# Expert loop: the gated activation is split into high and low fp32r parts before its transposition, with the buffers, PSUM banks and semaphores of that path rearranged

A Trainium2 kernel in raw Bass, reviewed for correctness before it was run.

## The reference

~~~python
import math
import jax
import jax.numpy as jnp
from jax import lax
import numpy as np
D_MODEL = 1024
BATCH = 1
SEQ = 256
DEPTH = 2
MEM_LEN = 256
EPS = 1e-6
MIX_WIDTH = D_MODEL
GROUP_WIDTH = MIX_WIDTH // 4
GLA_HEADS = 4
GLA_DV = GROUP_WIDTH // GLA_HEADS
GLA_DK = GLA_DV // 2
GLA_RANK = 16
GLA_TAU = 16.0
GLA_CHUNK = 64
POOL_WINDOWS = (2, 4, 8, 16)
POOL_GROUPS = len(POOL_WINDOWS)
POOL_CG = GROUP_WIDTH // POOL_GROUPS
DSA_HEADS = 4
DSA_DH = GROUP_WIDTH // DSA_HEADS
IDX_HEADS = 8
IDX_DIM = 32
DSA_TOPK_MAX = 256
DSA_QBLOCK = 128
SGU_GROUPS = 4
SGU_CHUNK = 128
SGU_CG = GROUP_WIDTH // SGU_GROUPS
REL_BUCKETS = 32
REL_MAX_DIST = 128
XA_HEADS = 4
XA_DH = 64
D_FF = 2816
N_EXPERTS = 8
TOP_K = 2
D_FF_EXPERT = 3584
IN_SPLITS = (
    GLA_HEADS * GLA_DK, GLA_HEADS * GLA_DK, GROUP_WIDTH, GROUP_WIDTH, GLA_RANK,
    GROUP_WIDTH,
    GROUP_WIDTH, GROUP_WIDTH, GROUP_WIDTH, IDX_HEADS * IDX_DIM, IDX_DIM, IDX_HEADS,
    2 * GROUP_WIDTH,
)
IN_WIDTH = sum(IN_SPLITS)
kernel_name = 'hybrid_parallel_group_block'
F32 = jnp.float32
def rmsnorm(x, g):
    xf = x.astype(F32)
    y = xf * lax.rsqrt(jnp.mean(xf * xf, axis=-1, keepdims=True) + EPS)
    return (y * g.astype(F32)).astype(x.dtype)
def split_cols(z, sizes):
    outs, off = [], 0
    for s in sizes:
        outs.append(z[..., off:off + s])
        off += s
    return outs
def rel_bucket(dist):
    n = jnp.maximum(dist, 0)
    max_exact = REL_BUCKETS // 2
    nf = jnp.maximum(n, 1).astype(F32)
    large = max_exact + (jnp.log(nf / max_exact) / math.log(REL_MAX_DIST / max_exact)
                         * (REL_BUCKETS - max_exact)).astype(jnp.int32)
    large = jnp.minimum(large, REL_BUCKETS - 1)
    return jnp.where(n < max_exact, n, large)
def gla_mixer(q, k, v, g_out, a_low, wa2, ba, norm_g):
    B, T, _ = q.shape
    C = GLA_CHUNK
    N = T // C
    logit = (a_low @ wa2 + ba).astype(F32)
    log_a = jax.nn.log_sigmoid(logit) / GLA_TAU
    def heads(t, d):
        return t.reshape(B, N, C, GLA_HEADS, d).transpose(0, 3, 1, 2, 4).astype(F32)
    qh = heads(q, GLA_DK) * (GLA_DK ** -0.5)
    kh = heads(k, GLA_DK)
    vh = heads(v, GLA_DV)
    b = jnp.cumsum(heads(log_a, GLA_DK), axis=3)
    q_t = qh * jnp.exp(b)
    k_t = kh * jnp.exp(-b)
    causal = jnp.tril(jnp.ones((C, C), dtype=bool))
    att = jnp.where(causal, jnp.einsum('bhnik,bhnjk->bhnij', q_t, k_t), 0.0)
    o_intra = jnp.einsum('bhnij,bhnjv->bhniv', att, vh)
    b_last = b[:, :, :, -1:, :]
    chunk_kv = jnp.einsum('bhnck,bhncv->bhnkv', kh * jnp.exp(b_last - b), vh)
    decay = jnp.exp(b_last[:, :, :, 0, :])
    def step(S, inp):
        dec_n, kv_n = inp
        return S * dec_n[..., None] + kv_n, S
    S0 = jnp.zeros((B, GLA_HEADS, GLA_DK, GLA_DV), F32)
    _, S_start = lax.scan(step, S0, (jnp.moveaxis(decay, 2, 0), jnp.moveaxis(chunk_kv, 2, 0)))
    S_start = jnp.moveaxis(S_start, 0, 2)
    o = o_intra + jnp.einsum('bhnck,bhnkv->bhncv', q_t, S_start)
    o = o * lax.rsqrt(jnp.mean(o * o, axis=-1, keepdims=True) + EPS)
    o = o.transpose(0, 2, 3, 1, 4).reshape(B, T, GLA_HEADS * GLA_DV) * norm_g.astype(F32)
    return (o * jax.nn.silu(g_out.astype(F32))).astype(q.dtype)
def pool_mixer(u, w, b, scale):
    B, T, _ = u.shape
    uf = u.astype(F32)
    csum = jnp.concatenate([jnp.zeros((B, 1, GROUP_WIDTH), F32), jnp.cumsum(uf, axis=1)], axis=1)
    tpos = jnp.arange(T)
    outs = []
    for gi, win in enumerate(POOL_WINDOWS):
        c = csum[:, :, gi * POOL_CG:(gi + 1) * POOL_CG]
        hi = c[:, 1:]
        lo = jnp.pad(c[:, :T + 1 - win], ((0, 0), (win - 1, 0), (0, 0)))
        cnt = jnp.minimum(tpos + 1, win).astype(F32)[None, :, None]
        outs.append((hi - lo) / cnt - uf[:, :, gi * POOL_CG:(gi + 1) * POOL_CG])
    p = jnp.stack(outs, axis=2)
    y = jnp.einsum('btgc,gcd->btgd', p, w.astype(F32)) + b.astype(F32)
    return (y.reshape(B, T, GROUP_WIDTH) * scale.astype(F32)).astype(u.dtype)
def dsa_mixer(q, k, v, qi, ki, wi, rel_bias):
    B, T, _ = q.shape
    topk = min(DSA_TOPK_MAX, T // 4)
    n_blk = T // DSA_QBLOCK
    qh = q.reshape(B, T, DSA_HEADS, DSA_DH)
    kh = k.reshape(B, T, DSA_HEADS, DSA_DH)
    vh = v.reshape(B, T, DSA_HEADS, DSA_DH)
    qih = qi.reshape(B, T, IDX_HEADS, IDX_DIM)
    kif = ki.astype(F32)
    w_idx = wi.astype(F32) * (IDX_HEADS ** -0.5)
    spos = jnp.arange(T)
    gather = jax.vmap(lambda arr, idx: arr[idx])
    def block(blk):
        t0 = blk * DSA_QBLOCK
        tpos = t0 + jnp.arange(DSA_QBLOCK)
        q_b = lax.dynamic_slice_in_dim(qh, t0, DSA_QBLOCK, axis=1).astype(F32)
        qi_b = lax.dynamic_slice_in_dim(qih, t0, DSA_QBLOCK, axis=1).astype(F32)
        w_b = lax.dynamic_slice_in_dim(w_idx, t0, DSA_QBLOCK, axis=1)
        dots = jnp.einsum('bqhd,bsd->bqsh', qi_b, kif) * (IDX_DIM ** -0.5)
        score = jnp.einsum('bqsh,bqh->bqs', jax.nn.relu(dots), w_b)
        visible = spos[None, :] <= tpos[:, None]
        score = jnp.where(visible[None], score, -jnp.inf)
        _, sel = lax.top_k(score, topk)
        k_sel = gather(kh, sel).astype(F32)
        v_sel = gather(vh, sel).astype(F32)
        dist = tpos[None, :, None] - sel
        bias = rel_bias[rel_bucket(dist)].astype(F32)
        logits = jnp.einsum('bqhd,bqkhd->bqkh', q_b, k_sel) * (DSA_DH ** -0.5) + bias
        logits = jnp.where((dist >= 0)[..., None], logits, -jnp.inf)
        p = jax.nn.softmax(logits, axis=2)
        return jnp.einsum('bqkh,bqkhd->bqhd', p, v_sel).astype(q.dtype)
    out = lax.map(block, jnp.arange(n_blk))
    return out.transpose(1, 0, 2, 3, 4).reshape(B, T, DSA_HEADS * DSA_DH)
def sgu_mixer(zuv, ln_g, ln_b, w_s, b_s):
    B, T, _ = zuv.shape
    z = jax.nn.gelu(zuv.astype(F32))
    u, v = z[..., :GROUP_WIDTH], z[..., GROUP_WIDTH:]
    mu = jnp.mean(v, axis=-1, keepdims=True)
    var = jnp.mean(jnp.square(v - mu), axis=-1, keepdims=True)
    vn = (v - mu) * lax.rsqrt(var + EPS) * ln_g.astype(F32) + ln_b.astype(F32)
    vn = vn.reshape(B, T // SGU_CHUNK, SGU_CHUNK, SGU_GROUPS, SGU_CG)
    ws = w_s.astype(F32) * jnp.tril(jnp.ones((SGU_CHUNK, SGU_CHUNK), F32))
    mixed = jnp.einsum('gts,bnsgc->bntgc', ws, vn) + b_s.astype(F32).T[None, None, :, :, None]
    return (u * mixed.reshape(B, T, GROUP_WIDTH)).astype(zuv.dtype)
def hybrid_mixer(hn, w_in, gla_wa2, gla_ba, gla_norm, pool_w, pool_b, pool_scale,
                 sgu_ln_g, sgu_ln_b, sgu_w, sgu_b, w_out, rel_bias):
    z = hn @ w_in
    (a_q, a_k, a_v, a_g, a_lr, b_u, c_q, c_k, c_v, c_qi, c_ki, c_wi, d_uv) = split_cols(z, IN_SPLITS)
    o_a = gla_mixer(a_q, a_k, a_v, a_g, a_lr, gla_wa2, gla_ba, gla_norm)
    o_b = pool_mixer(b_u, pool_w, pool_b, pool_scale)
    o_c = dsa_mixer(c_q, c_k, c_v, c_qi, c_ki, c_wi, rel_bias)
    o_d = sgu_mixer(d_uv, sgu_ln_g, sgu_ln_b, sgu_w, sgu_b)
    return jnp.concatenate([o_a, o_b, o_c, o_d], axis=-1) @ w_out
def cross_attn(hn, mem, norm_mem, wq, wkv, wo):
    B, T, _ = hn.shape
    q = (hn @ wq).reshape(B, T, XA_HEADS, XA_DH).astype(F32)
    kv = rmsnorm(mem, norm_mem) @ wkv
    M = mem.shape[1]
    k = kv[..., :XA_HEADS * XA_DH].reshape(B, M, XA_HEADS, XA_DH).astype(F32)
    v = kv[..., XA_HEADS * XA_DH:].reshape(B, M, XA_HEADS, XA_DH).astype(F32)
    p = jax.nn.softmax(jnp.einsum('bthd,bmhd->bhtm', q, k) * (XA_DH ** -0.5), axis=-1)
    o = jnp.einsum('bhtm,bmhd->bthd', p, v).reshape(B, T, XA_HEADS * XA_DH).astype(hn.dtype)
    return o @ wo
def swiglu(h, w1, w3, w2):
    return (jax.nn.silu(h @ w1) * (h @ w3)) @ w2
def moe_swiglu(h, router, w1, w3, w2):
    logits = (h @ router).astype(F32)
    top_v, top_i = lax.top_k(logits, TOP_K)
    gates = jax.nn.softmax(top_v, axis=-1)
    dense_gate = jnp.sum(jax.nn.one_hot(top_i, N_EXPERTS, dtype=F32) * gates[..., None], axis=-2)
    y = jnp.zeros(h.shape, F32)
    for e in range(N_EXPERTS):
        y = y + swiglu(h, w1[e], w3[e], w2[e]).astype(F32) * dense_gate[..., e:e + 1]
    return y.astype(h.dtype)
def setup_inputs(seed: int = 0) -> dict:
    key = jax.random.key(seed)
    ks = jax.random.split(key, 30)
    n_dense = (DEPTH + 1) // 2
    n_moe = DEPTH // 2
    def nrm(k, shape, fan_in):
        return jax.random.normal(k, shape, F32) * (fan_in ** -0.5)
    def gain(k, shape):
        return 1.0 + 0.05 * jax.random.normal(k, shape, F32)
    def small(k, shape):
        return 0.02 * jax.random.normal(k, shape, F32)
    return {
        'x': jax.random.normal(ks[0], (BATCH, SEQ, D_MODEL), F32),
        'mem': jax.random.normal(ks[1], (BATCH, MEM_LEN, D_MODEL), F32),
        'rel_bias': 0.5 * jax.random.normal(ks[2], (REL_BUCKETS, DSA_HEADS), F32),
        'final_norm': gain(ks[3], (D_MODEL,)),
        'norm_mix': gain(ks[4], (DEPTH, D_MODEL)),
        'w_in': nrm(ks[5], (DEPTH, D_MODEL, IN_WIDTH), D_MODEL),
        'gla_wa2': nrm(ks[6], (DEPTH, GLA_RANK, GLA_HEADS * GLA_DK), GLA_RANK),
        'gla_ba': small(ks[7], (DEPTH, GLA_HEADS * GLA_DK)),
        'gla_norm': gain(ks[8], (DEPTH, GROUP_WIDTH)),
        'pool_w': nrm(ks[9], (DEPTH, POOL_GROUPS, POOL_CG, POOL_CG), POOL_CG),
        'pool_b': small(ks[10], (DEPTH, POOL_GROUPS, POOL_CG)),
        'pool_scale': gain(ks[11], (DEPTH, GROUP_WIDTH)),
        'sgu_ln_g': gain(ks[12], (DEPTH, GROUP_WIDTH)),
        'sgu_ln_b': small(ks[13], (DEPTH, GROUP_WIDTH)),
        'sgu_w': nrm(ks[14], (DEPTH, SGU_GROUPS, SGU_CHUNK, SGU_CHUNK), SGU_CHUNK),
        'sgu_b': gain(ks[15], (DEPTH, SGU_GROUPS, SGU_CHUNK)),
        'w_out': nrm(ks[16], (DEPTH, MIX_WIDTH, D_MODEL), MIX_WIDTH),
        'norm_xa': gain(ks[17], (DEPTH, D_MODEL)),
        'norm_mem': gain(ks[18], (DEPTH, D_MODEL)),
        'xa_wq': nrm(ks[19], (DEPTH, D_MODEL, XA_HEADS * XA_DH), D_MODEL),
        'xa_wkv': nrm(ks[20], (DEPTH, D_MODEL, 2 * XA_HEADS * XA_DH), D_MODEL),
        'xa_wo': nrm(ks[21], (DEPTH, XA_HEADS * XA_DH, D_MODEL), XA_HEADS * XA_DH),
        'norm_ffn': gain(ks[22], (DEPTH, D_MODEL)),
        'ffn_w1': nrm(ks[23], (n_dense, D_MODEL, D_FF), D_MODEL),
        'ffn_w3': nrm(ks[24], (n_dense, D_MODEL, D_FF), D_MODEL),
        'ffn_w2': nrm(ks[25], (n_dense, D_FF, D_MODEL), D_FF),
        'router': nrm(ks[26], (n_moe, D_MODEL, N_EXPERTS), D_MODEL),
        'moe_w1': nrm(ks[27], (n_moe, N_EXPERTS, D_MODEL, D_FF_EXPERT), D_MODEL),
        'moe_w3': nrm(ks[28], (n_moe, N_EXPERTS, D_MODEL, D_FF_EXPERT), D_MODEL),
        'moe_w2': nrm(ks[29], (n_moe, N_EXPERTS, D_FF_EXPERT, D_MODEL), D_FF_EXPERT),
    }
def reference(x, mem, rel_bias, final_norm, norm_mix, w_in, gla_wa2, gla_ba, gla_norm,
              pool_w, pool_b, pool_scale, sgu_ln_g, sgu_ln_b, sgu_w, sgu_b, w_out,
              norm_xa, norm_mem, xa_wq, xa_wkv, xa_wo, norm_ffn,
              ffn_w1, ffn_w3, ffn_w2, router, moe_w1, moe_w3, moe_w2):
    h = x
    for i in range(DEPTH):
        h = h + hybrid_mixer(rmsnorm(h, norm_mix[i]), w_in[i], gla_wa2[i], gla_ba[i], gla_norm[i],
                             pool_w[i], pool_b[i], pool_scale[i], sgu_ln_g[i], sgu_ln_b[i],
                             sgu_w[i], sgu_b[i], w_out[i], rel_bias)
        h = h + cross_attn(rmsnorm(h, norm_xa[i]), mem, norm_mem[i], xa_wq[i], xa_wkv[i], xa_wo[i])
        hn = rmsnorm(h, norm_ffn[i])
        j = i // 2
        if i % 2 == 0:
            h = h + swiglu(hn, ffn_w1[j], ffn_w3[j], ffn_w2[j])
        else:
            h = h + moe_swiglu(hn, router[j], moe_w1[j], moe_w3[j], moe_w2[j])
    return rmsnorm(h, final_norm)
_drawn_inputs = setup_inputs
def setup_inputs(seed=0):
    import zlib
    import numpy as np
    out = dict(_drawn_inputs(seed))
    spreads = {}
    factors = {'gla_ba': 3.495, 'sgu_ln_b': 2.947, 'norm_xa': 3.422, 'norm_mem': 2.668}
    for name, (base, spread) in spreads.items():
        noise = np.random.default_rng([zlib.crc32(name.encode()), seed]).standard_normal(out[name].shape)
        drawn = base * np.exp(spread * noise) if base else spread * noise
        out[name] = jnp.asarray(drawn.astype(out[name].dtype))
    for name, factor in factors.items():
        out[name] = (out[name] * factor).astype(out[name].dtype)
    return out
~~~

## The kernel before

This version passed the check below.

Parts that the change does not touch are left out, as marked.

~~~python
import math
from contextlib import ExitStack
import numpy as np
import concourse.bass as bass
from concourse import mybir
P = 128
F32 = mybir.dt.float32
F32R = mybir.dt.float32r
I32 = mybir.dt.int32
U8 = mybir.dt.uint8
ALU = mybir.AluOpType
ACT = mybir.ActivationFunctionType
AX = mybir.AxisListType.X
SEQ, D, DEPTH, MEM = 256, 1024, 2, 256
TT = SEQ // P
KT = D // P
GW = 256
EPS = 1e-6
HEADS = 4
GLA_DK, GLA_DV, GLA_RANK, CHUNK = 32, 64, 16, 64
IDX_HEADS, IDX_DIM, TOPK = 8, 32, 64
DH = 64
WINDOWS = (2, 4, 8, 16)
PAD = 16
N_EXP, FE, FF = 8, 3584, 2816
BUCKETS, MAX_DIST = 32, 128
IN_W = 2616
RING = 7
LAYER_TURNS = 5
JOB_TURNS = 3
FC = 512
NCH = FE // FC
MAX_JOBS = N_EXP + 3
PIECE, NB = 1024, 4
QP = 4096 // PIECE
JOB_UNITS = [(1, 0), (3, 0)] + [x for c in range(1, NCH) for x in ((1, c), (3, c), (2, c - 1))] + [(2, NCH - 1)]
UNIT_OF = {x: u for u, x in enumerate(JOB_UNITS)}
JOB_PIECES = QP * len(JOB_UNITS)
FFN_TILES = (4, 3, 3, 3, 3, 3, 3)
FFN_PIECES = [x for f in range(FF // P) for x in ((1, f), (3, f), (2, f - 1)) if x[1] >= 0] + [(2, FF // P - 1)]
FFN_EARLY = 2
FFN_WHERE = [(c, k, n) for c, n in enumerate(FFN_TILES) for k in range(n)]
def after(unit):
    return QP * UNIT_OF[unit] + QP - 1 + NB
NEG, MARK, HALF = -3.0e38, -3.4e38, -3.2e38
C_AQ, C_AV, C_AG, C_LR, C_BU = 0, 256, 512, 768, 784
C_CQ, C_CK, C_CV, C_QI, C_KI, C_WI, C_UV = 1040, 1296, 1552, 1808, 2064, 2096, 2104
IN_UNITS = ((C_QI, C_UV), (0, 512), (C_AG, C_BU), (C_CQ, C_CV), (C_CV, C_QI), (C_BU, C_CQ), (C_UV, IN_W))
U_QI, U_A, U_AG, U_CQ, U_CV, U_BU, U_UV = range(7)
U_WKV, U_WOUT, U_WQ, U_WO = 0, 1, 5, 6
WOUT_ORDER = (1, 0, 3, 2)
R_MIX, R_XA, R_MEM, R_FFN, R_BA, R_PB, R_PS, R_SB, N_ROWS = 0, 8, 16, 24, 32, 33, 35, 37, 41
CONST = {}
_at = 0
for _name, _w in (("ident", P), ("vis", 256), ("reset", 256), ("bd", 256), ("tril", P), ("inv", 512),
                  ("before", P), ("ones", P), ("iota", P), ("eidx", 8), ("erev", 8)):
    CONST[_name] = (_at, _at + _w)
    _at += _w
CONST_W = _at
def shape_constants():
# ... lines 61 to 63 left out
    def put(name, v):
        c[:, CONST[name][0]:CONST[name][1]] = v
    put("ident", np.eye(P))
    put("vis", np.where(s[None, :] <= P + r[:, None], 0.0, NEG))
    put("reset", np.where(s % CHUNK == 0, 0.0, 1.0)[None, :])
# ... lines 69 to 80 left out
    gla = np.ascontiguousarray(np.tile(gla[:, None, :], (1, HEADS, 1)).reshape(P, HEADS * P)).astype(np.float32)
# ... lines 82 to 90 left out
def build(nc, A, out):
    ctx = ExitStack()
    with ctx:
        def sb(name, shape, dt=F32):
            return ctx.enter_context(nc.sbuf_tensor(name, shape, dt))
        def sem(name):
            return ctx.enter_context(nc.semaphore(name))
# ... lines 98 to 119 left out
        to_mem = nc.sbuf_base - base
        memT = sb("memT", [P, KT, MEM])
        stretch = nc.sbuf_base - base
        def over(name, shape):
            n = 4 * int(np.prod(shape[1:]))
            assert over.at + n <= over.end
            t = nc.alloc_sbuf_tensor_at(name, shape, F32R, offset=base + over.at, align_bytes=32)
            over.at += n
            return t
        over.at, over.end = 0, stretch
        w_hi, w_lo = over("w_hi", [P, NB, PIECE]), over("w_lo", [P, NB, PIECE])
        xg_hi, xg_lo = over("xg_hi", [P, KT, P]), over("xg_lo", [P, KT, P])
        at_hi, at_lo = over("at_hi", [P, 4, P]), over("at_lo", [P, 4, P])
        assert over.at <= stretch - 4096
        over.at, over.end = 8 * NB * PIECE, to_mem
        x_lo, fa_hi = over("x_lo", [P, KT, SEQ]), over("fa_hi", [P, 2, SEQ])
        uvg = sb("uvg", [P, TT, 512])
        bias = sb("bias", [P, HEADS, 256])
        r2_at = nc.sbuf_base
        r2 = sb("r2", [P, 2048])
        bc = sb("bc", [P, 3, GW])
        wsT = sb("wsT", [P, 4, P])
        pwbd = sb("pwbd", [P, 2, P])
        wa2 = sb("wa2", [GLA_RANK, P])
        prow = sb("prow", [N_ROWS, P])
        pcol = sb("pcol", [P, N_ROWS])
# ... lines 146 to 159 left out
        def cc(name, a=0, b=None):
            lo, hi = CONST[name]
            return cst[:, lo + a:hi if b is None else lo + b]
        ident = cc("ident")
        ps = [ctx.enter_context(nc.psum_tensor(f"bank{i}", [P, 512], F32)) for i in range(8)]
        def v3(t, a, b, x):
# ... lines 166 to 170 left out
        def count(layer, no, each, off):
            if isinstance(no, int):
                return each * (no - 1) + off
            return layer * (each * no[0]) + (each * (no[1] - 1) + off)
        memr = memT[:, :, :].rearrange("p k m -> p (k m)").rearrange("p (t d) -> p t d", t=2)
        xr = v3(r2, 0, 2048, 2)
        rel = v3(r2, 0, 2048, 8)
# ... lines 178 to 185 left out
        lgm = [v3(r2, 1024, 1536, 4), v3(gla, 0, 1024, 4)]
        prb = [v3(r2, 1536, 2048, 4), v3(r2, 0, 1024, 4)]
        pT_mix = [v3(glab, 0, 512, 4), v3(qidx, 0, 1024, 8)]
        prx = [v3(r2, 0, 1024, 4), v3(r2, 1024, 2048, 4)]
        pT_x = [v3(qidx, 0, 1024, 8), v3(gla, 0, 1024, 8)]
        oc = v3(Sst[:, :, :].rearrange("p a b -> p (a b)"), 0, 512, 2)
        wsr = uvg[:, 0, :].rearrange("p (g s) -> p g s", g=4)
        osq = v3(kdec, 0, 512, 2)
        vn = uvg[:, :, 256:512]
        oxT = kT
        f_sil = v3(uvg[:, 1, :], 0, 512, 2)
        xnf = xnT[:, :, :].rearrange("p k m -> p (k m)")
        j_sil = [memT[:, 4 + 2 * i:6 + 2 * i, :].rearrange("p a b -> p (a b)") for i in range(2)]
        j_act = wsT[:, :, :].rearrange("p a b -> p (a b)")
        yrow = uvg[:, :, :].rearrange("p a b -> p (a b)")
        hot, hotg, hotgT = (bc[:, i, :].rearrange("p (t s) -> p t s", t=2) for i in range(3))
        fnorm = bias[:, :, :].rearrange("p h x -> p (h x)")
        hank = [kxT, vx]
        ss, rms, rs = st[:, 0:2], st[:, 2:4], st[:, 4:6]
        s_mx, s_sum, s_rec = st[:, 8:16], st[:, 16:24], st[:, 24:32]
        s_bn, s_ag, s_vm, s_vr = st[:, 32:44], st[:, 44:48], st[:, 48:50], st[:, 50:52]
        s_og, s_or = st[:, 52:60], st[:, 60:68]
        s_d, s_e, s_g = st[:, 68:70], st[:, 70:72], st[:, 72:76]
        names = """loaded_h loaded_mem loaded_cst loaded_const loaded_prow loaded_par loaded_fnorm bias_row bias_rows bias_hank stored v_chain a_chain
            g_chain bias_ps hank_ps bias_done h_upd rms_ready diag_ready rows0_ps xT_ps xT_v xT_a
            par_free zeroed wkv_scaled pcol_ps pcol_done wsm_done ws_ps ws_done la_ready ls_ready b_ready
            eb_ready qe_ready r2_zero qbd_done kd_ready att_ps att_done kd_ps kdr_done kv_ps s_ready o_ps osq
            ms_gla r_gla og_done pool_out vms vr vn_done sg_ps od_done pt1_ps pt0_ps pt1_v pt1_a pt0_v pv_ps
            oc_done mt_ps mt_v mt_a xpv_ps ox_done xo_ps xo_done f_y f_x f_xh f_h f_s f_a  rlog_ps top_diff top_exp
            sel_ready rank_ps jobs_ready j_h1 j_h3 j_s j_a j_tps j_th j_t j_yps j_yv j_ya j_g j_gps j_gtps j_gh j_gl
            j_gt j_c1 j_cv loaded_nffn hi_ready lo_ready piece_free fin scored dots_ps rel lg p xmx xp xpt_ps xpt_a lg_ps xlg_ps xpt_v""".split()
        S = {n: sem(n) for n in names}
        arrived = [sem(f"arrived{i}") for i in range(RING)]
        slot_free = [sem(f"slot_free{i}") for i in range(RING)]
        GROUPS = ("qi", "ki", "a", "av", "lr", "ag", "logit", "q", "k", "cv", "bu", "uv0", "uv1", "kx", "vx", "y", "xq", "wout", "xout")
        ENDS = {"ki": (U_QI, 0), "av": (U_A, 0), "ag": (U_AG, 0), "k": (U_CQ, 0), "cv": (U_CV, 0), "bu": (U_BU, 0),
                "uv1": (U_UV, 0), "vx": (U_WKV, 1), "xq": (U_WQ, 1), "wout": (U_WOUT + 3, 1), "xout": (U_WO, 1)}
        g_ps = {n: slot_free[ENDS[n][0]] if n in ENDS else sem(f"ps_{n}") for n in GROUPS}
        g_ev = {n: sem(f"ev_{n}") for n in GROUPS if n not in ("logit", "wout", "xout")}
        consts, glam, onehot, flip = A["consts"], A["glam"], A["onehot"], A["flip"]
        rev = nc.dram_tensor("bias_scratch", (HEADS, 384), F32, kind="Internal")
        block = ctx.enter_context(nc.Block())
        def chain(eng, s):
            n = [0]
            def link(ins):
                n[0] += 1
                ins.then_inc(s, 1)
                eng.wait_ge(s, n[0])
            def restart():
                n[0] = 0
                eng.sem_clear(s)
            return link, restart
        def rows(ap, n):
            return ap.rearrange("(r c) -> r c", c=P)
# ... lines 240 to 251 left out
        def _(sp):
# ... lines 253 to 330 left out
            with sp.Fori(0, N_EXP) as j:
                job_loads(j, j)
            sp.wait_ge(S["jobs_ready"], 1)
            n_jobs = sp.value_load(tabi[0:1, 0:1], min_val=N_EXP, max_val=MAX_JOBS)
            with sp.If(n_jobs > N_EXP):
# ... lines 336 to 397 left out
        def _(act):
# ... lines 399 to 411 left out
            with act.Fori(0, DEPTH) as layer:
# ... lines 413 to 424 left out
                restart()
                def out_of(name, dst, src, func=ACT.Copy):
                    group(name)
                    act.activation(dst, src, func).then_inc(g_ev[name], 1)
                def parameters():
                    act.wait_ge(S["pcol_ps"], L1)
                    act.activation(pcol[:, :], ps[3][:, 0:N_ROWS], ACT.Copy).then_inc(S["pcol_done"], 1)
                    act.wait_ge(S["pcol_done"], L1)
                norm(0, R_MIX, parameters)
                with act.If(layer < 1):
                    act.wait_ge(S["bias_ps"], 1)
                    act.activation(gla[0:HEADS, 512:896], ps[7][0:HEADS, 0:384], ACT.Copy).then_inc(S["bias_row"], 1)
                group("ki")
                for q in range(4):
# ... lines 439 to 452 left out
                act.wait_ge(S["ws_ps"], L1)
                act.activation(wsT[:, :, :], v3(ps[4], 0, 512, 4), ACT.Copy).then_inc(S["ws_done"], 1)
                out_of("a", gla[:, 0:512], ps[6][:, :])
                out_of("av", av[:, :, :], v3(ps[7], 0, 512, 2))
# ... lines 457 to 481 left out
                act.wait_ge(S["kd_ps"], L1)
                act.activation(kdr, v3(ps[2], 0, 256, 2), ACT.Copy).then_inc(S["kdr_done"], 1)
                out_of("bu", bu[:, :, PAD:PAD + SEQ], v3(ps[6], 0, 512, 2))
                out_of("uv0", uvg[:, 0, :], ps[7][:, :], ACT.Gelu_apprx_tanh)
# ... lines 486 to 502 left out
                act.wait_ge(S["pt1_ps"], L1)
                act.activation(pT_mix[1][:, 4:8, :], v3(ps[1], 0, 512, 4), ACT.Copy).then_inc(S["pt1_a"], 1)
                act.wait_ge(S["mt_ps"], L1)
                act.activation(mixT[:, 6:8, :], v3(ps[6], 0, 512, 2), ACT.Copy).then_inc(S["mt_a"], 1)
                norm(1, R_XA)
                out_of("xq", qT[:, :, :], v3(ps[4], 0, 512, 2))
# ... lines 509 to 516 left out
                for t in range(TT):
                    act.wait_ge(S["xpt_ps"], second if t else first)
                    act.activation(pT_x[t][:, 4:8, :], v3(ps[5 + 2 * t], 0, 512, 4), ACT.Copy)\
                       .then_inc(S["xpt_a"], 1)
                def split(i):
# ... lines 522 to 525 left out
                    act.wait_ge(S["piece_free"], i + 1)
                    act.activation(as_piece(w, ffn_buf(w_hi, i)), weights, ACT.Copy).then_inc(S["hi_ready"], 1)
                def early():
                    with act.If(layer < 1):
# ... lines 530 to 533 left out
                with act.If(layer < 1):
                    act.wait_ge(S["xT_v"], 4)
                    act.wait_ge(S["xT_a"], 4)
                    for k2 in range(2):
                        act.activation(x_hi[:, 4 * k2:4 * k2 + 4, :], xnT[:, 4 * k2:4 * k2 + 4, :], ACT.Copy)\
                           .then_inc(S["f_xh"], 1)
                    act.wait_ge(S["f_x"], 2)
                    def silu(f):
                        act.wait_ge(S["f_h"], f + 1)
                        act.activation(f_sil[:, f % 2, :], ps[f % 2][:, 0:256], ACT.Silu).then_inc(S["f_s"], 1)
                    for i in range(FFN_EARLY, len(FFN_PIECES)):
                        if i >= NB and FFN_PIECES[i - NB][0] == 3:
                            silu(FFN_PIECES[i - NB][1])
                        split(i)
                    silu(FF // P - 1)
            act.wait_ge(S["top_diff"], 1)
            act.activation(s_e, s_d, ACT.Exp).then_inc(S["top_exp"], 1)
            def gather_hi(n):
                act.wait_ge(S["j_gps"], n)
                for b in range(2):
                    i = act.activation(xg_hi[:, 4 * b:4 * b + 4, :], v3(ps[2 + b], 0, 512, 4), ACT.Copy)
                i.then_inc(S["j_gh"], 1)
            def yrow_out(n):
                act.wait_ge(S["j_yps"], n)
                act.activation(yrow[:, 512:1024], ps[7][:, :], ACT.Copy).then_inc(S["j_ya"], 1)
            def transposed(n):
                act.wait_ge(S["j_tps"], n)
                act.activation(at_hi[:, :, :], v3(ps[4], 0, 512, 4), ACT.Copy).then_inc(S["j_th"], 1)
            gather_hi(1)
            act.wait_ge(S["jobs_ready"], 1)
            n_jobs = act.value_load(tabi[0:1, 0:1], min_val=N_EXP, max_val=MAX_JOBS)
            with act.Fori(0, n_jobs) as j:
                cn = [act.snap(j * NCH + (c + 1)) for c in range(NCH)]
                j1, j2, pieces = act.snap(j + 1), act.snap(j + 2), act.snap(j * JOB_PIECES + len(FFN_PIECES))
                landed = [act.snap(j * (16 * JOB_TURNS) + 16 * (2 * LAYER_TURNS - 3 + t + 1)) for t in range(JOB_TURNS)]
                for i in range(JOB_PIECES):
                    if i == NB - 1:
                        yrow_out(j1)
                    for c in range(NCH):
                        if i == after((1, c)):
                            act.wait_ge(S["j_h1"], cn[c])
                            act.activation(j_sil[c % 2], ps[2 * (c % 2)][:, :], ACT.Silu).then_inc(S["j_s"], 1)
                        if c < NCH - 1 and i == after((1, c + 1)) + 1:
                            transposed(cn[c])
                    if i == JOB_PIECES - 1:
                        transposed(cn[NCH - 1])
                    u, q = i // QP, i % QP
                    if q == 0:
                        act.wait_ge(arrived[u % RING], landed[u // RING])
                    act.wait_ge(S["piece_free"], pieces + (i + 1))
                    act.activation(w_hi[:, i % NB, :], ring[:, u % RING, PIECE * q:PIECE * q + PIECE], ACT.Copy)\
                       .then_inc(S["hi_ready"], 1)
                gather_hi(j2)
            yrow_out(n_jobs + 1)
            act.wait_ge(S["j_cv"], n_jobs + 1)
            act.activation(st[:, 92:93], eps[:, :], ACT.Copy)
            restart()
            for t in range(TT):
                root_mean(h, xr[:, t, :], t)
        @block.vector
        def _(dve):
            link, restart = chain(dve, S["v_chain"])
            mult, add, sub, amax, amin = ALU.mult, ALU.add, ALU.subtract, ALU.max, ALU.min
            def inverse_mean(dst, src, n):
                link(dve.tensor_scalar(dst, src, 1.0 / n, EPS, mult, add))
                return dve.reciprocal(dst, dst)
            def factors(layer, no):
                for t in range(TT):
                    dve.wait_ge(S["rms_ready"], count(layer, no, 2, t + 1))
                    link(dve.reciprocal(rs[:, t:t + 1], rms[:, t:t + 1]))
                    dve.tensor_scalar(diag[:, t, :], ident, rs[:, t:t + 1], None, mult)\
                       .then_inc(S["diag_ready"], 1)
            def normed_out(layer, no, dst, g0, bank0=0):
# ... lines 607 to 621 left out
            with dve.Fori(0, DEPTH) as layer:
# ... lines 623 to 633 left out
                def update(u, banks, ready):
# ... lines 635 to 639 left out
                    dve.wait_ge(S["h_upd"], 8 if u == 2 else layer * 6 + (2 * u + 4))
                restart()
                def out_of(name, dst, src):
                    group(name)
# ... lines 644 to 791 left out
                def split(i):
                    w = FFN_PIECES[i][0]
                    _, _, _, weights = ffn_piece(i)
                    dve.wait_ge(S["hi_ready"], i + 1)
                    dve.tensor_tensor(as_piece(w, ffn_buf(w_lo, i)), weights, as_piece(w, ffn_buf(w_hi, i)), sub)\
                       .then_inc(S["lo_ready"], 1)
                def early():
# ... lines 799 to 802 left out
                with dve.If(layer < 1):
                    dve.wait_ge(S["xT_v"], 4)
                    for k2 in range(2):
                        ks = slice(4 * k2, 4 * k2 + 4)
                        dve.wait_ge(S["f_xh"], k2 + 1)
                        dve.tensor_tensor(x_lo[:, ks, :], xnT[:, ks, :], x_hi[:, ks, :], sub).then_inc(S["f_x"], 1)
                    def hidden(f):
                        dve.wait_ge(S["f_s"], f + 1)
                        link(dve.tensor_tensor(f_sil[:, f % 2, :], f_sil[:, f % 2, :], ps[f % 2][:, 256:512], mult))
                        link(dve.tensor_copy(fa_hi[:, f % 2, :], f_sil[:, f % 2, :]))
                        dve.tensor_tensor(fa_lo[:, f % 2, :], f_sil[:, f % 2, :], fa_hi[:, f % 2, :], sub)                           .then_inc(S["f_a"], 1)
                    for i in range(FFN_EARLY, len(FFN_PIECES)):
                        if i >= NB and FFN_PIECES[i - NB][0] == 3:
                            hidden(FFN_PIECES[i - NB][1])
                        split(i)
# ... lines 818 to 822 left out
                                          jobt[:, t, 1, bass.ds(j, 1)] if gated else None,
                                          ALU.is_equal, mult if gated else ALU.bypass)
                return i
            def gather_lo(n):
                dve.wait_ge(S["j_gh"], n)
                for b in range(2):
                    i = dve.tensor_tensor(xg_lo[:, 4 * b:4 * b + 4, :], v3(ps[2 + b], 0, 512, 4),
                                          xg_hi[:, 4 * b:4 * b + 4, :], sub)
                i.then_inc(S["j_gl"], 1)
            def yrow_out(n):
                dve.wait_ge(S["j_yps"], n)
                dve.tensor_copy(yrow[:, 0:512], ps[6][:, :]).then_inc(S["j_yv"], 1)
            def transposed(n):
                dve.wait_ge(S["j_th"], n)
                dve.tensor_tensor(at_lo[:, :, :], v3(ps[4], 0, 512, 4), at_hi[:, :, :], sub).then_inc(S["j_t"], 1)
            def combined(n):
                dve.wait_ge(S["j_c1"], n)
                add_rows((4, 5, 6, 7)).then_inc(S["j_cv"], 1)
            restart()
            scf = score[:, :, :].rearrange("p a b -> p (a b)")
            def r3(i):
                return v3(scf, 16 * i, 16 * i + 16, 2)
            lg, eq, k1, lg2, k2, sel, gate, pos, tmp = (r3(i) for i in range(9))
            best = [scf[:, 160 + 2 * i:162 + 2 * i] for i in range(4)]
            def rep(v):
                return v.unsqueeze(2).broadcast_to([P, TT, N_EXP])
            def per_tile(v):
# ... lines 850 to 863 left out
            first_best(lg2, best[2], best[3], k2)
            dve.tensor_tensor(s_d, best[2], best[0], sub).then_inc(S["top_diff"], 1)
            dve.tensor_tensor(sel, k1, k2, add).then_inc(S["sel_ready"], 1)
            dve.wait_ge(S["top_exp"], 1)
            link(dve.tensor_scalar(s_g[:, 0:2], s_e, 1.0, None, add))
            link(dve.reciprocal(s_g[:, 0:2], s_g[:, 0:2]))
            link(dve.tensor_tensor(s_g[:, 2:4], s_e, s_g[:, 0:2], mult))
            link(dve.tensor_tensor(k1, k1, rep(s_g[:, 0:2]), mult))
            link(dve.tensor_tensor(k2, k2, rep(s_g[:, 2:4]), mult))
            link(dve.tensor_tensor(gate, k1, k2, add))
            dve.wait_ge(S["sel_ready"], 1)
            dve.wait_ge(S["rank_ps"], 1)
            link(dve.scalar_tensor_tensor(pos, sel, 1000.0, v3(ps[5], 0, 16, 2), mult, add))
            link(dve.tensor_scalar(pos, pos, 1000.0, None, sub))
            link(dve.memset(jobt[:, :, 0, MAX_JOBS:], -1.0))
            link(dve.memset(jobt[:, :, 1, MAX_JOBS:], 0.0))
            link(dve.tensor_copy(jobt[:, :, 0, 0:N_EXP], pos))
            link(dve.tensor_copy(jobt[:, :, 1, 0:N_EXP], gate))
            slots_of(hot, 0, False).then_inc(S["j_g"], 1)
            over, upto, pick, one = (scf[:, 192 + 8 * i:200 + 8 * i] for i in range(4))
            cnt = scf[:, 224:230]
            link(dve.tensor_scalar(over, ps[5][:, 16:24], float(P), None, ALU.is_gt))
            link(dve.tensor_tensor_scan(upto, cc("ones", 0, 8), over, 0.0, mult, add))
            for x in range(MAX_JOBS - N_EXP):
                link(dve.scalar_tensor_tensor(pick, upto, float(x + 1), over, ALU.is_equal, mult))
                for k, src in ((0, pos), (1, gate)):
                    link(dve.tensor_tensor(tmp, src, per_tile(pick), mult))
                    link(dve.tensor_reduce(cnt[:, 0:2], tmp, AX, add))
                    link(dve.tensor_scalar(jobt[:, :, k, N_EXP + x:N_EXP + x + 1], cnt[:, 0:2].unsqueeze(2),
                                           float(-P if k == 0 else 0), None, add))
                link(dve.tensor_tensor(one, pick, cc("eidx"), mult))
                link(dve.tensor_reduce(cnt[:, 3 + x:4 + x], one, AX, add))
            link(dve.tensor_scalar(cnt[:, 2:3], upto[:, 7:8], float(N_EXP), None, add))
            dve.tensor_copy(tabi[0:1, 0:4], cnt[0:1, 2:6]).then_inc(S["jobs_ready"], 1)
            gather_lo(1)
            dve.wait_ge(S["jobs_ready"], 1)
            n_jobs = dve.value_load(tabi[0:1, 0:1], min_val=N_EXP, max_val=MAX_JOBS)
            dve.memset(hotgT, 0.0).then_inc(S["j_gt"], 1)
            with dve.Fori(0, n_jobs) as j:
                cn = [dve.snap(j * NCH + (c + 1)) for c in range(NCH)]
                j1, j2, pieces = dve.snap(j + 1), dve.snap(j + 2), dve.snap(j * JOB_PIECES + len(FFN_PIECES))
                for i in range(JOB_PIECES):
                    if i == NB - 1:
                        yrow_out(j1)
                    for c in range(NCH):
                        if i == after((3, c)):
                            dve.wait_ge(S["j_s"], cn[c])
                            dve.wait_ge(S["j_h3"], cn[c])
                            dve.tensor_tensor(j_act, j_sil[c % 2], ps[2 * (c % 2) + 1][:, :], mult).then_inc(S["j_a"], 1)
                        if c < NCH - 1 and i == after((1, c + 1)) + 1:
                            transposed(cn[c])
                    if i == after((3, 0)):
                        combined(j1)
                        slots_of(hotg, j, True)
                        slots_of(hot, j1, False).then_inc(S["j_g"], 1)
                    if i == JOB_PIECES - 1:
                        transposed(cn[NCH - 1])
                    u, q = i // QP, i % QP
                    dve.wait_ge(S["hi_ready"], pieces + (i + 1))
                    dve.tensor_tensor(w_lo[:, i % NB, :], ring[:, u % RING, PIECE * q:PIECE * q + PIECE],
                                      w_hi[:, i % NB, :], sub).then_inc(S["lo_ready"], 1)
                gather_lo(j2)
                dve.wait_ge(S["j_gtps"], j1)
                dve.tensor_copy(hotgT, v3(ps[5], 0, 256, 2)).then_inc(S["j_gt"], 1)
            yrow_out(n_jobs + 1)
            combined(n_jobs + 1)
            dve.wait_ge(S["j_cv"], n_jobs + 1)
            dve.memset(st[:, 95:96], 0.0)
            restart()
            dve.wait_ge(S["loaded_fnorm"], 16)
            for t in range(TT):
                dve.wait_ge(S["rms_ready"], 14 + t + 1)
                link(dve.reciprocal(rs[:, t:t + 1], rms[:, t:t + 1]))
                dve.scalar_tensor_tensor(xr[:, t, :], h[:, t, :], rs[:, t:t + 1], fnorm, mult, mult)\
                   .then_inc(S["fin"], 1)
        @block.tensor
        def _(pe):
            mm = pe.matmul
            def transposes(layer, no, src, bank0=0):
                for t in range(TT):
                    pe.wait_ge(S["diag_ready"], count(layer, no, 2, t + 1))
                    for kt in range(KT):
                        if not isinstance(no, int) and t == 0 and kt == KT - 2:
                            pe.wait_ge(S["pcol_done"], layer + 1)
                        i = mm(xT(kt, bank0)[:, P * t:P * t + P], src[:, t, P * kt:P * kt + P], diag[:, t, :],
                               start=True, stop=True)
                        if t and kt % 2:
                            i.then_inc(S["xT_ps"], 1)
                pe.wait_ge(S["xT_v"], count(layer, no, 1, 1))
                pe.wait_ge(S["xT_a"], count(layer, no, 1, 1))
            def on_features(dst, w, src=xnT):
                for k in range(KT):
                    i = mm(dst, w[:, k, :], src[:, k, :], start=k == 0, stop=k == KT - 1)
                return i
            def on_tokens(dst, w, t, src=xnT):
                for k in range(KT):
                    i = mm(dst, src[:, k, P * t:P * t + P], w[:, k, :], start=k == 0, stop=k == KT - 1)
                return i
            pe.wait_ge(S["loaded_cst"], 16)
# ... lines 963 to 967 left out
            def split_products(i, steps, ends, rows0=False):
                n = 0
                for dst, xh, xl, wh, wl, opens, closes in steps:
                    for x, y in ((xh, wh), (xl, wh), (xh, wl)):
                        ins = mm(dst, x, y, start=opens and n % 3 == 0, stop=closes and n % 3 == 2)
                        if n == 0:
                            ins.then_inc(S["piece_free"], 1)
                        elif n == 1 and ends is not None:
                            ins.then_inc(slot_free[ends], 1)
                        elif n == 5 and rows0:
                            ins.then_inc(S["rows0_ps"], 1)
                        n += 1
                return ins
            with pe.Fori(0, DEPTH) as layer:
# ... lines 982 to 988 left out
                pe.wait_ge(S["loaded_prow"], prow_in)
                mm(ps[3][:, 64:65], ident, ident[:, 0:1], start=True, stop=True)
                pe.transpose(ps[3][:, 0:N_ROWS], prow[:, :], ident[0:N_ROWS, 0:N_ROWS]).then_inc(S["pcol_ps"], 1)
                transposes(layer, norm_no(layer, 0), h)
                pe.wait_ge(S["loaded_par"], par)
                with pe.If(layer < 1):
                    pe.wait_ge(S["loaded_const"], 48)
                    mm(ps[7][0:HEADS, 0:384], kdec[0:BUCKETS, 0:HEADS], gla[0:BUCKETS, 0:384], start=True, stop=True)\
                        .then_inc(S["bias_ps"], 1)
                pe.wait_ge(arrived[U_QI], landed[0])
# ... lines 999 to 1048 left out
                pe.wait_ge(g_ev["lr"], L1)
                mm(ps[6][:, 0:256], wa2[:, :], lrT, start=True, stop=True).then_inc(g_ps["logit"], 1)
                pe.wait_ge(arrived[U_CQ], landed[0])
                pe.wait_ge(g_ev["av"], L1)
# ... lines 1053 to 1155 left out
                i.then_inc(S["pt0_ps"], 1)
                def transpose_rows(bank, src):
                    for k in range(2):
                        for t in range(TT):
# ... lines 1160 to 1247 left out
            i.then_inc(S["rlog_ps"], 1)
            pe.wait_ge(S["sel_ready"], 1)
            sel = score[:, :, :].rearrange("p a b -> p (a b)")[:, 80:96]
            before_, ones = cc("before"), cc("ones")
            mm(ps[5][:, 0:8], before_, sel[:, 0:8], start=True, stop=True)
            mm(ps[5][:, 8:16], before_, sel[:, 8:16], start=True, stop=False)
            mm(ps[5][:, 8:16], ones, sel[:, 0:8], start=False, stop=True)
            mm(ps[5][:, 16:24], ones, sel[:, 0:8], start=True, stop=False)
            mm(ps[5][:, 16:24], ones, sel[:, 8:16], start=False, stop=True).then_inc(S["rank_ps"], 1)
            def gather(n):
                pe.wait_ge(S["j_g"], n)
                for kt in range(KT):
                    for t in range(TT):
                        i = mm(ps[2 + kt // 4][:, P * (kt % 4):P * (kt % 4) + P], xr[:, t, P * kt:P * kt + P],
                               hot[:, t, :], start=t == 0, stop=t == TT - 1)
                i.then_inc(S["j_gps"], 1)
            gather(1)
            for half in range(2):
                for q in range(2):
                    i = mm(ps[6 + half][:, 256 * q:256 * q + 256], zeros[:, 0:P], zeros[:, :], start=True, stop=True)
            i.then_inc(S["j_yps"], 1)
            def combine(n):
                pe.wait_ge(S["j_gt"], n)
                for half, ready in ((0, "j_yv"), (1, "j_ya")):
                    pe.wait_ge(S[ready], n)
                    for t in range(TT):
                        i = mm(ps[4 + 2 * t + half][:, :], hotgT[:, t, :], yrow[:, 512 * half:512 * half + 512],
                               start=True, stop=True)
                i.then_inc(S["j_c1"], 1)
            pe.wait_ge(S["jobs_ready"], 1)
            n_jobs = pe.value_load(tabi[0:1, 0:1], min_val=N_EXP, max_val=MAX_JOBS)
            with pe.Fori(0, n_jobs) as j:
                cn = [pe.snap(j * NCH + (c + 1)) for c in range(NCH)]
                j1, j2, pieces = pe.snap(j + 1), pe.snap(j + 2), pe.snap(j * JOB_PIECES + len(FFN_PIECES))
                def products(w, c):
                    u = UNIT_OF[w, c]
                    for q in range(QP):
# ... lines 1285 to 1288 left out
                        for part in range(2):
                            if w == 2:
                                dst, xh, xl = ps[6 + part], at_hi[:, q, :], at_lo[:, q, :]
                                opens, closes = c == 0 and q == 0, c == NCH - 1 and q == QP - 1
                            else:
                                k = 2 * q + part
                                dst, xh, xl = ps[2 * (c % 2) + (w == 3)], xg_hi[:, k, :], xg_lo[:, k, :]
                                opens, closes = k == 0, k == KT - 1
                            cols = slice(FC * part, FC * part + FC)
                            steps.append((dst[:, :], xh, xl, hi[:, cols], lo[:, cols], opens, closes))
                        ins = split_products(i, steps, u % RING if q == QP - 1 else None)
                    return ins
                def transpose_act(c):
                    pe.wait_ge(S["j_a"], cn[c])
                    for f in range(4):
                        i = pe.transpose(ps[4][:, P * f:P * f + P], j_act[:, P * f:P * f + P], ident)
                    i.then_inc(S["j_tps"], 1)
                pe.wait_ge(S["j_gl"], j1)
                products(1, 0).then_inc(S["j_h1"], 1)
                products(3, 0).then_inc(S["j_h3"], 1)
                combine(j1)
                for c in range(1, NCH):
                    products(1, c).then_inc(S["j_h1"], 1)
                    if c == 1:
                        pe.wait_ge(S["j_cv"], j1)
                    transpose_act(c - 1)
                    products(3, c).then_inc(S["j_h3"], 1)
                    pe.wait_ge(S["j_t"], cn[c - 1])
                    products(2, c - 1)
                transpose_act(NCH - 1)
                for t in range(TT):
                    i = pe.transpose(ps[5][:, P * t:P * t + P], hotg[:, t, :], ident)
                i.then_inc(S["j_gtps"], 1)
                gather(j2)
                pe.wait_ge(S["j_t"], cn[NCH - 1])
                products(2, NCH - 1).then_inc(S["j_yps"], 1)
            combine(n_jobs + 1)
INPUTS = ("x", "mem", "rel_bias", "final_norm", "norm_mix", "w_in", "gla_wa2", "gla_ba", "gla_norm", "pool_w", "pool_b",
          "pool_scale", "sgu_ln_g", "sgu_ln_b", "sgu_w", "sgu_b", "w_out", "norm_xa", "norm_mem", "xa_wq", "xa_wkv",
          "xa_wo", "norm_ffn", "ffn_w1", "ffn_w3", "ffn_w2", "router", "moe_w1", "moe_w3", "moe_w2")
def kernel(**inputs):
    import numpy as _np
    import concourse.bacc as _bacc
    from concourse import mybir as _mybir
# ... lines 1333 to 1337 left out
    aps = {name: nc.dram_tensor(f"in_{name}", a.shape, _mybir.dt.from_np(a.dtype), kind="ExternalInput").ap()
           for name, a in arrays.items()}
    out = nc.dram_tensor("out", arrays["x"].shape, _mybir.dt.from_np(arrays["x"].dtype), kind="ExternalOutput").ap()
# ... lines 1341 to 1344 left out
~~~

## The change

The mixture-of-experts loop transposed the fp32 activation with `pe.transpose`, then ACT and DVE split the transposed result into `at_hi` and `at_lo`. This version makes the vector engine split `j_act` into `a_hi` and `a_lo` first, transposes both with fp32r matmuls against `ident_r`, and lets ACT alone copy the two results out of banks 4 and 5. The aim is cheaper PE transposes and no ACT-to-DVE hand-over between transposition and second product. To make room, `j_sil` becomes a single buffer and the `hotg` transposition moves to bank 0.

~~~diff
--- before.py
+++ after.py
@@ -129,9 +129,11 @@
         over.at, over.end = 0, stretch
         w_hi, w_lo = over("w_hi", [P, NB, PIECE]), over("w_lo", [P, NB, PIECE])
         xg_hi, xg_lo = over("xg_hi", [P, KT, P]), over("xg_lo", [P, KT, P])
         at_hi, at_lo = over("at_hi", [P, 4, P]), over("at_lo", [P, 4, P])
-        assert over.at <= stretch - 4096
+        a_hi, a_lo = over("a_hi", [P, FC]), over("a_lo", [P, FC])
+        ident_r = over("ident_r", [P, P])
+        assert over.at <= stretch - 2048
         over.at, over.end = 8 * NB * PIECE, to_mem
         x_lo, fa_hi = over("x_lo", [P, KT, SEQ]), over("fa_hi", [P, 2, SEQ])
         uvg = sb("uvg", [P, TT, 512])
         bias = sb("bias", [P, HEADS, 256])
@@ -194,9 +196,9 @@
         vn = uvg[:, :, 256:512]
         oxT = kT
         f_sil = v3(uvg[:, 1, :], 0, 512, 2)
         xnf = xnT[:, :, :].rearrange("p k m -> p (k m)")
-        j_sil = [memT[:, 4 + 2 * i:6 + 2 * i, :].rearrange("p a b -> p (a b)") for i in range(2)]
+        j_sil = memT[:, 6:8, :].rearrange("p a b -> p (a b)")
         j_act = wsT[:, :, :].rearrange("p a b -> p (a b)")
         yrow = uvg[:, :, :].rearrange("p a b -> p (a b)")
         hot, hotg, hotgT = (bc[:, i, :].rearrange("p (t s) -> p t s", t=2) for i in range(3))
         fnorm = bias[:, :, :].rearrange("p h x -> p (h x)")
@@ -211,9 +213,9 @@
             par_free zeroed wkv_scaled pcol_ps pcol_done wsm_done ws_ps ws_done la_ready ls_ready b_ready
             eb_ready qe_ready r2_zero qbd_done kd_ready att_ps att_done kd_ps kdr_done kv_ps s_ready o_ps osq
             ms_gla r_gla og_done pool_out vms vr vn_done sg_ps od_done pt1_ps pt0_ps pt1_v pt1_a pt0_v pv_ps
             oc_done mt_ps mt_v mt_a xpv_ps ox_done xo_ps xo_done f_y f_x f_xh f_h f_s f_a  rlog_ps top_diff top_exp
-            sel_ready rank_ps jobs_ready j_h1 j_h3 j_s j_a j_tps j_th j_t j_yps j_yv j_ya j_g j_gps j_gtps j_gh j_gl
+            sel_ready rank_ps jobs_ready j_h1 j_h3 j_s j_a j_tps j_t j_yps j_yv j_ya j_g j_gps j_gtps j_gh j_gl
             j_gt j_c1 j_cv loaded_nffn hi_ready lo_ready piece_free fin scored dots_ps rel lg p xmx xp xpt_ps xpt_a lg_ps xlg_ps xpt_v""".split()
         S = {n: sem(n) for n in names}
         arrived = [sem(f"arrived{i}") for i in range(RING)]
         slot_free = [sem(f"slot_free{i}") for i in range(RING)]
@@ -557,9 +559,10 @@
                 act.wait_ge(S["j_yps"], n)
                 act.activation(yrow[:, 512:1024], ps[7][:, :], ACT.Copy).then_inc(S["j_ya"], 1)
             def transposed(n):
                 act.wait_ge(S["j_tps"], n)
-                act.activation(at_hi[:, :, :], v3(ps[4], 0, 512, 4), ACT.Copy).then_inc(S["j_th"], 1)
+                act.activation(at_hi[:, :, :], v3(ps[4], 0, 512, 4), ACT.Copy)
+                act.activation(at_lo[:, :, :], v3(ps[5], 0, 512, 4), ACT.Copy).then_inc(S["j_t"], 1)
             gather_hi(1)
             act.wait_ge(S["jobs_ready"], 1)
             n_jobs = act.value_load(tabi[0:1, 0:1], min_val=N_EXP, max_val=MAX_JOBS)
             with act.Fori(0, n_jobs) as j:
@@ -571,9 +574,11 @@
                         yrow_out(j1)
                     for c in range(NCH):
                         if i == after((1, c)):
                             act.wait_ge(S["j_h1"], cn[c])
-                            act.activation(j_sil[c % 2], ps[2 * (c % 2)][:, :], ACT.Silu).then_inc(S["j_s"], 1)
+                            if c:
+                                act.wait_ge(S["j_a"], cn[c - 1])
+                            act.activation(j_sil, ps[2 * (c % 2)][:, :], ACT.Silu).then_inc(S["j_s"], 1)
                         if c < NCH - 1 and i == after((1, c + 1)) + 1:
                             transposed(cn[c])
                     if i == JOB_PIECES - 1:
                         transposed(cn[NCH - 1])
@@ -831,11 +836,8 @@
                 i.then_inc(S["j_gl"], 1)
             def yrow_out(n):
                 dve.wait_ge(S["j_yps"], n)
                 dve.tensor_copy(yrow[:, 0:512], ps[6][:, :]).then_inc(S["j_yv"], 1)
-            def transposed(n):
-                dve.wait_ge(S["j_th"], n)
-                dve.tensor_tensor(at_lo[:, :, :], v3(ps[4], 0, 512, 4), at_hi[:, :, :], sub).then_inc(S["j_t"], 1)
             def combined(n):
                 dve.wait_ge(S["j_c1"], n)
                 add_rows((4, 5, 6, 7)).then_inc(S["j_cv"], 1)
             restart()
@@ -878,8 +880,9 @@
             link(dve.memset(jobt[:, :, 0, MAX_JOBS:], -1.0))
             link(dve.memset(jobt[:, :, 1, MAX_JOBS:], 0.0))
             link(dve.tensor_copy(jobt[:, :, 0, 0:N_EXP], pos))
             link(dve.tensor_copy(jobt[:, :, 1, 0:N_EXP], gate))
+            link(dve.tensor_copy(ident_r[:, :], ident))
             slots_of(hot, 0, False).then_inc(S["j_g"], 1)
             over, upto, pick, one = (scf[:, 192 + 8 * i:200 + 8 * i] for i in range(4))
             cnt = scf[:, 224:230]
             link(dve.tensor_scalar(over, ps[5][:, 16:24], float(P), None, ALU.is_gt))
@@ -899,8 +902,9 @@
             dve.wait_ge(S["jobs_ready"], 1)
             n_jobs = dve.value_load(tabi[0:1, 0:1], min_val=N_EXP, max_val=MAX_JOBS)
             dve.memset(hotgT, 0.0).then_inc(S["j_gt"], 1)
             with dve.Fori(0, n_jobs) as j:
+                restart()
                 cn = [dve.snap(j * NCH + (c + 1)) for c in range(NCH)]
                 j1, j2, pieces = dve.snap(j + 1), dve.snap(j + 2), dve.snap(j * JOB_PIECES + len(FFN_PIECES))
                 for i in range(JOB_PIECES):
                     if i == NB - 1:
@@ -908,24 +912,22 @@
                     for c in range(NCH):
                         if i == after((3, c)):
                             dve.wait_ge(S["j_s"], cn[c])
                             dve.wait_ge(S["j_h3"], cn[c])
-                            dve.tensor_tensor(j_act, j_sil[c % 2], ps[2 * (c % 2) + 1][:, :], mult).then_inc(S["j_a"], 1)
-                        if c < NCH - 1 and i == after((1, c + 1)) + 1:
-                            transposed(cn[c])
+                            link(dve.tensor_tensor(j_act, j_sil, ps[2 * (c % 2) + 1][:, :], mult))
+                            link(dve.tensor_copy(a_hi[:, :], j_act))
+                            dve.tensor_tensor(a_lo[:, :], j_act, a_hi[:, :], sub).then_inc(S["j_a"], 1)
                     if i == after((3, 0)):
                         combined(j1)
                         slots_of(hotg, j, True)
                         slots_of(hot, j1, False).then_inc(S["j_g"], 1)
-                    if i == JOB_PIECES - 1:
-                        transposed(cn[NCH - 1])
                     u, q = i // QP, i % QP
                     dve.wait_ge(S["hi_ready"], pieces + (i + 1))
                     dve.tensor_tensor(w_lo[:, i % NB, :], ring[:, u % RING, PIECE * q:PIECE * q + PIECE],
                                       w_hi[:, i % NB, :], sub).then_inc(S["lo_ready"], 1)
                 gather_lo(j2)
                 dve.wait_ge(S["j_gtps"], j1)
-                dve.tensor_copy(hotgT, v3(ps[5], 0, 256, 2)).then_inc(S["j_gt"], 1)
+                dve.tensor_copy(hotgT, v3(ps[0], 0, 256, 2)).then_inc(S["j_gt"], 1)
             yrow_out(n_jobs + 1)
             combined(n_jobs + 1)
             dve.wait_ge(S["j_cv"], n_jobs + 1)
             dve.memset(st[:, 95:96], 0.0)
@@ -1299,12 +1301,14 @@
                         ins = split_products(i, steps, u % RING if q == QP - 1 else None)
                     return ins
                 def transpose_act(c):
                     pe.wait_ge(S["j_a"], cn[c])
-                    for f in range(4):
-                        i = pe.transpose(ps[4][:, P * f:P * f + P], j_act[:, P * f:P * f + P], ident)
+                    for bank, a in ((4, a_hi), (5, a_lo)):
+                        for f in range(4):
+                            i = mm(ps[bank][:, P * f:P * f + P], a[:, P * f:P * f + P], ident_r[:, :], start=True, stop=True)
                     i.then_inc(S["j_tps"], 1)
                 pe.wait_ge(S["j_gl"], j1)
+                pe.wait_ge(S["j_gt"], j1)
                 products(1, 0).then_inc(S["j_h1"], 1)
                 products(3, 0).then_inc(S["j_h3"], 1)
                 combine(j1)
                 for c in range(1, NCH):
@@ -1316,9 +1320,9 @@
                     pe.wait_ge(S["j_t"], cn[c - 1])
                     products(2, c - 1)
                 transpose_act(NCH - 1)
                 for t in range(TT):
-                    i = pe.transpose(ps[5][:, P * t:P * t + P], hotg[:, t, :], ident)
+                    i = pe.transpose(ps[0][:, P * t:P * t + P], hotg[:, t, :], ident)
                 i.then_inc(S["j_gtps"], 1)
                 gather(j2)
                 pe.wait_ge(S["j_t"], cn[NCH - 1])
                 products(2, NCH - 1).then_inc(S["j_yps"], 1)
~~~

## The check

The check is the build for the chip, then a run in the instruction-level simulator with its race detector on. The run must end, and the outputs must be finite and agree with the reference within bounds. The ways it can end:

A. it passes
B. a data race: two accesses to the same memory (SBUF, PSUM or DRAM) that nothing orders, a PSUM bank conflict among them
C. a semaphore race: a wait that different increments can meet, or an increment or clear that is not ordered with a wait and can change what the wait sees
D. deadlock or hang: instructions wait on each other for ever, whether the build finds the cycle, the simulator stops, or the run times out
E. NaN or inf turns up in an output or on the way
F. wrong values: finite, but they differ from the reference by more than the check allows
G. a read of memory that was never written or still holds another tile's data, or an access out of bounds
H. the build refuses the kernel: no space, an operand or instruction that the hardware rules do not allow, or a check of the builder such as low-precision accumulation
I. the chip stops the program with an error

## The review, before the run

**SBUF space.** The overlay held 32768 (`w_*`) + 8192 (`xg_*`) + 4096 (`at_*`) = 45056 bytes. `a_hi` and `a_lo` add 4096 and `ident_r` adds 512, giving 49664, so the assertion needs `stretch` >= 51712. The `x_lo`/`fa_hi` overlay proves `to_mem` >= 43008, hence `stretch` >= 51200. The last 512 bytes are not proven by the lines shown. Cutting `j_sil` to `memT[:, 6:8]` and relaxing the bound to 2048 suggests a computed fit. The assertion also keeps the overlay off `j_sil`.

**Reuse of `memT` bytes.** DVE writes `ident_r` after `dve.wait_ge(S["rank_ps"], 1)`, which follows all PE work of both layers. DVE first writes `a_hi` later still.

**`j_sil`, one buffer.**
- ACT writes chunk c only after `act.wait_ge(S["j_a"], cn[c - 1])`, and `j_a` follows DVE's read.
- For c = 0 of a later trip, ACT has already passed `transposed(cn[NCH - 1])`. That needs `j_tps`, and PE gives it only after `j_a` of chunk 6.

**`a_hi`, `a_lo`.**
- The two `link` calls order the same-engine read-after-write pairs. PE waits for `j_a`, which sits on the last of the three instructions.
- DVE's rewrite for c+1 waits for `j_h3` of c+1, issued after `transpose_act(c)` in PE order. Across trips, `products(3, 0)` does the same.

**`at_hi`, `at_lo`.** ACT writes them after `j_tps` of c, and PE issues that after `products(2, c-1)`. `j_t` sits on the second ACT copy, as `gather_hi` already does. It is still one increment per chunk, so `cn` is right.

**Banks 4 and 5.**
- `transpose_act(0)` follows the `j_cv` wait, so `add_rows` has read both banks.
- Later calls follow the `j_t` wait of the previous chunk.
- `combine` in the next trip follows `j_t` of chunk 6.
- Each transposition block starts and stops alone, so repeated starts in one bank lose no partial sum.

**Bank 0.**
- The `hotg` transposition follows `j_a` of chunk 6. DVE had waited for `j_s`, so ACT's read of bank 0 and DVE's read of bank 1 are over.
- DVE reads bank 0 after `j_gtps`. The next `products(1, 0)` is held by the new `pe.wait_ge(S["j_gt"], j1)`.
- `j_gt` is 1 from the memset plus one per finished trip, exactly `j + 1` at trip j.

**Deadlock.**
- There are 21 units and 84 pieces. For c >= 1, `after((1, c))` = 12c+3 and `after((3, c))` = 12c+7.
- ACT's new wait at 12c+3 is for a DVE step at 12c-5. That step needs only earlier ACT pieces, silu at or before 12c-9, and the finished third-weight product.
- PE waits for `j_t` of c-1 after pieces 12c to 12c+3. ACT reaches that copy at 12c+4 without needing the product that waits for it.
- At the end, `transposed` stands before piece 83, and DVE's split for chunk 6 at piece 79. No cycle.

**`v_chain`.** The trip now has 14 links, and `restart()` at the loop head clears the semaphore and the Python count. Every increment is waited for by DVE before the next trip. No other engine uses the semaphore, and the layer loop already has this form. Code after the loop restarts before its next link.

**Removed `j_th`.** Both visible users are gone. DVE's other orderings use other semaphores, such as `hi_ready`, `j_c1`, `j_gh` and `j_gtps`.

**Layout and numerics.** The Trainium skill's TensorE page gives matmul as `lhsT.T @ rhs`, so `a_block.T @ I` is the wanted transpose. Operands are written as F32R by DVE, as with `fa_hi`. Multiplying an already rounded value by one keeps it, so `at_hi` and `at_lo` hold the former values.

**Least trust.** `assert over.at <= stretch - 2048`, because the sizes before `memT` are not visible; next, the semaphore clear inside the job loop.

Chances: A 86%, B 4%, C 2%, D 2%, E 0.5%, F 1.5%, G 0.5%, H 3%, I 0.5%.

Forecast: A

## The result

The version passed the check.

## Which parts matter

Each of these was run through the same check:

- the change without its part at lines 215 to 561 (from `sel_ready rank_ps jobs_ready j_h1 j_h3 j_s j_a j_tps j_th j_t j_yps j_`) of the kernel before: deadlocked ("DeadlockException: Deadlock detected! / simulate(): machine quiescent with 7 timeline(s) still parked — deadlock: /   core 0 I-1260: parked on SemWait { wait: SyncWait { sync_type: semaphore, id: 204, ant_name: Some("piece_free"), wait_mode: sem_ge_reg, wait_value: None, wait_reg: Some("Activation_tmp_1257") }, receive_overhead_ns: 8 }")
- the change without its part at lines 575 to 837 (from `act.activation(j_sil[c % 2], ps[2 * (c % 2)][:, :], ACT.Silu).then_inc`) of the kernel before: was refused by the build ("AssertionError: activation partition size mismatch: AP[0] has 512 partitions, AP[1] has 128 partitions /   line 1346, in kernel: build(nc, aps, out) /   line 399, in build: @block.scalar")
- the change without its part at lines 927 to 1320 (from `dve.tensor_copy(hotgT, v3(ps[5], 0, 256, 2)).then_inc(S["j_gt"], 1)`) of the kernel before: failed with a data race ("PsumBankConflict: PSUM bank conflict (core 0): Activation READ(bank5) and the earlier PE WRITE(bank5) both use PSUM bank 5, partitions 0-31, and nothing orders them: the earlier instruction is PE instruction #2798 and engine Activation is only synchronized with PE instructions through #2796. Two engines may not access one 2048-byte PSUM bank within the same 32-partition quadrant at the same time, reads included and whether or not their bytes overlap (here partitions 0-127 on PE and 0-127 on Activation): the bank is one single-ported RAM per partition and")

## Why

The evidence that decides is the pass itself plus three runs, each with one part left out. Two of them test ordering directly.

**Who announces `at_hi` and `at_lo`.** On PE, `transpose_act(c - 1)` comes first, then `products(3, c)`, then `pe.wait_ge(S["j_t"], cn[c - 1])`, then `products(2, c - 1)`. On ACT, `transposed` waits for `j_tps` and increments `j_t` on its second copy, once per chunk.

With the part at lines 215 to 561 left out, ACT still increments `j_th`, DVE no longer has `transposed`, and nothing increments `j_t`. PE then stops at its `j_t` wait, ahead of the product that would consume the next pieces. ACT, which fills pieces ahead, runs out of free buffers behind it. The deadlock report has ACT parked on `piece_free`, which fits.

**Bank 5.** `transpose_act` now fills banks 4 and 5, and `j_tps` sits on the last matmul of both. ACT's read of `ps[5]` is therefore ordered.

With lines 927 to 1320 left out, `transpose_act` fills bank 4 alone again and the new `j_gt` wait is gone as well. The `hotg` transposes still write `ps[5]` after `j_tps`, while ACT copies `at_lo` from `ps[5]`. The run reports ACT's read and a PE write in bank 5, with ACT synchronised only through an earlier PE instruction. In that run the other PE writes to bank 5 in the loop come from `combine`, and the `j_cv` wait and the next `j_tps` stand between them and ACT. That points to the `hotg` transposes, so they had to move or be made to wait for ACT's copy.

**Bank 0.** PE writes `hotg` there after `j_a` of chunk 6. By then ACT's Silu of bank 0 is done, because DVE waited for `j_s`. DVE copies it out and increments `j_gt`. `pe.wait_ge(S["j_gt"], j1)` holds the next `products(1, 0)`: one increment from the memset plus one per finished trip gives j + 1. `combine` also waits for `j_gt`, but only after `products(1, 0)` has written bank 0. DVE's first `lo_ready` increment of the next trip also follows its copy of bank 0, so if `products` waits for `lo_ready` (those lines are left out), the new line is a second guard. It was not left out alone.

**Single `j_sil`.** Within a trip, for c >= 1, ACT overwrites it only after `act.wait_ge(S["j_a"], cn[c - 1])`, and `j_a` is on the last of DVE's three instructions. Between trips, chunk 6's `transposed` gives the same order. The run without lines 575 to 837 says nothing about this wait. Its build stopped because `j_sil[c % 2]` now indexes partitions.

**`a_hi`, `a_lo` and the chain.** `link` orders product, copy and subtraction. DVE rewrites `a_hi` after the next `j_h3`, which PE issues after the previous transposition. `restart()` at the loop head makes the waits hold in every trip. Without it the semaphore would already exceed the waited values from the second trip on, and the waits would be empty (not run).

**Space.** The overlay ends at 49664 bytes. `assert over.at <= stretch - 2048` keeps it off `memT[:, 6:8]`, the last 2048 bytes, and the build accepted it. Keeping two `j_sil` buffers would have needed 53760 (not run); whether that fits is not visible.

**Numbers.** Multiplying already rounded F32R parts by `ident_r` should return them unchanged. The pass shows agreement within the bounds, not bit equality with the earlier version.

The evidence does not settle which of the untested waits the race detector would have flagged, or whether the version is faster.

## On a chip

The pass does not show that fp32r matmuls by `ident_r` return the split parts bit for bit on silicon, nor that they are cheaper there; nothing shown supports either. The `link` waits between DVE's dependent instructions matter on a chip too: the Trainium skill's VectorE page reports stale same-engine reads when no semaphore stands between them.

## The review in hindsight

The forecast was right. The deciding steps were the bank 0 and `j_gt` count ("exactly `j + 1` at trip j"), the banks 4 and 5 ordering through `j_cv` and `j_t`, and "still one increment per chunk" for `j_t`. Two of the runs with a part left out failed on such points: without ACT's `j_t` increment the program deadlocked, and with `hotg` still in bank 5 it raised a bank conflict.

One step has a real but harmless slip. The review limits its formulas to c >= 1, then places the awaited DVE step "at 12c-5" and the earlier Silu at 12c-9. For c = 1 these refer to chunk 0, whose units follow another pattern: `after((3, 0))` is 11 and `after((1, 0))` is 7, not 7 and 3. Both still come before ACT's wait at piece 15, so the conclusion stands.

The least trust went to the space assertion, which the build then accepted.

## What to carry to other kernels

When a hand-over moves from one engine to another, find the new increment for every wait that stays: leaving out the part with the new `j_t` increment deadlocked the program. When a PSUM bank gets a second use, list every later write to it, including small transposes issued just after the semaphore the reader waits for; one such write raised the bank conflict here. The Trainium skill's PSUM page gives the unit to check: order accesses by bank and quadrant, not by address.
